# A change to a kernel

A Trainium2 kernel in raw Bass. Each change is traced through the code before it is run; then its result is given, and at the end why.

## The inputs

From the reference program:

~~~python
D_MODEL = 1024
BATCH = 1
SEQ = 128
DEPTH = 1
DEC_BATCH = 1
DEC_SEQ = 2048
PAST_LEN = 128
GRID_W = 64
D_MIX = D_MODEL
D_ATT = D_MIX // 2
D_CONV = D_MIX - D_ATT
HEAD_DIM = 64
V_DIM = 2 * HEAD_DIM
N_ATT_HEADS = D_ATT // V_DIM
CONV_W = 3
ROPE_FREQS = HEAD_DIM // 4
ROPE_BASE = 10000.0
Q_BLOCK = 128
EPS = 1e-6
SPLITS = (D_ATT, D_ATT, D_ATT, D_ATT, D_CONV, D_CONV, D_CONV, D_CONV)
D_IN = sum(SPLITS)
kernel_name = "hymba_diffattn_shortconv_dit_step"
_drawn_inputs = setup_inputs
def setup_inputs(seed: int = 0) -> dict:
    key = jax.random.key(seed)
    ks = jax.random.split(key, 20)
    f = jnp.float32
    nrm = lambda k, s, sc: jax.random.normal(k, s, f) * sc
    return {
        "x_prompt": nrm(ks[0], (BATCH, SEQ, D_MODEL), 1.0),
        "x_sample": nrm(ks[1], (DEC_BATCH, DEC_SEQ, D_MODEL), 1.0),
        "cache_k": nrm(ks[2], (DEC_BATCH, DEPTH, PAST_LEN, N_ATT_HEADS, 2, HEAD_DIM), 1.0),
        "cache_v": nrm(ks[3], (DEC_BATCH, DEPTH, PAST_LEN, N_ATT_HEADS, V_DIM), 1.0),
        "c": nrm(ks[4], (DEC_BATCH, D_MODEL), 1.0),
        "c_ctx": nrm(ks[5], (D_MODEL,), 1.0),
        "norm_w": 1.0 + nrm(ks[6], (DEPTH, D_MODEL), 0.02),
        "w_ada": nrm(ks[7], (DEPTH, D_MODEL, 3 * D_MODEL), 0.5 * D_MODEL ** -0.5),
        "b_ada": nrm(ks[8], (DEPTH, 3 * D_MODEL), 0.02),
        "w_in": nrm(ks[9], (DEPTH, D_MODEL, D_IN), D_MODEL ** -0.5),
        "q_norm_w": 1.0 + nrm(ks[10], (DEPTH, HEAD_DIM), 0.02),
        "k_norm_w": 1.0 + nrm(ks[11], (DEPTH, HEAD_DIM), 0.02),
        "lambda_q1": nrm(ks[12], (DEPTH, HEAD_DIM), 0.1),
        "lambda_k1": nrm(ks[13], (DEPTH, HEAD_DIM), 0.1),
        "lambda_q2": nrm(ks[14], (DEPTH, HEAD_DIM), 0.1),
        "lambda_k2": nrm(ks[15], (DEPTH, HEAD_DIM), 0.1),
        "subln_w": 1.0 + nrm(ks[16], (DEPTH, V_DIM), 0.02),
        "conv_w": nrm(ks[17], (DEPTH, CONV_W, D_CONV), CONV_W ** -0.5),
        "conv_b": nrm(ks[18], (DEPTH, D_CONV), 0.02),
        "w_out": nrm(ks[19], (DEPTH, D_MIX, D_MODEL), D_MIX ** -0.5),
    }
def setup_inputs(seed=0):
    import zlib
    import numpy as np
    out = dict(_drawn_inputs(seed))
    spreads = {}
    factors = {'cache_k': 8.0,
     'cache_v': 8.0,
     'norm_w': 2.843,
     'q_norm_w': 8.0,
     'k_norm_w': 2.739,
     'lambda_q1': 8.0,
     'lambda_k1': 4.597,
     'lambda_q2': 64.0,
     'lambda_k2': 8.0,
     'subln_w': 64.0,
     'conv_b': 26.682}
    for name, (base, spread) in spreads.items():
        noise = np.random.default_rng([zlib.crc32(name.encode()), seed]).standard_normal(out[name].shape)
        drawn = base * np.exp(spread * noise) if base else spread * noise
        out[name] = __import__('jax').numpy.asarray(drawn.astype(out[name].dtype))
    for name, factor in factors.items():
        out[name] = (out[name] * factor).astype(out[name].dtype)
    return out
~~~

## The kernel

This version passes the check below. Parts that the changes do not touch are left out, as marked.

~~~python
import math
from contextlib import ExitStack
import numpy as np
import concourse.bass as bass
from concourse import mybir
F32 = mybir.dt.float32
F32R = mybir.dt.float32r
ALU = mybir.AluOpType
ACT = mybir.ActivationFunctionType
AX = mybir.AxisListType
P = 128
D = 1024
DJ = D // P
SAMPLE, PROMPT, CACHE = 2048, 128, 128
T = SAMPLE + PROMPT
KEYS = SAMPLE + CACHE
KCOLS = KEYS + PROMPT
H = 4
HD = 64
N = 512
NG = -(-T // N)
GW = -(-T // (NG * 64)) * 64
GROUPS = [(g * GW, min(GW, T - g * GW)) for g in range(NG)]
TG = NG - 1
# ... lines 25 to 28 left out
KT = KEYS // P
# ... lines 30 to 36 left out
QT = SAMPLE // P
NORM_AT = {2: 0, 4: 1, 5: 2, 6: 3}
ITS = H * QT // 4
TGROUPS = [(0, 4), (4, 4), (8, 4), (12, 4), (16, 1)]
PIECES = [(0, 1024), (1024, SAMPLE), (SAMPLE, KEYS)]
PARTS = [(1, 1024, 1536), (1, 1536, SAMPLE), (2, SAMPLE, KEYS)]
S_COMB, S_TR, S_PV, S_OUT = 1, 2, 4, 6
# ... lines 44 to 49 stand in the diff
    eng.wait_ge(sem, value)
def hymba_layer(nc, a):
    spill = {}
    for name, shape in (("k", [H, 2, P, KCOLS]), ("q", [H, 2, P, T]), ("v", [H, P, TILES, P]),
                        ("ga", [H, P, T]), ("cv", [H, 2, P, T]), ("att", [H, P, T])):
        spill[name] = nc.dram_tensor(f"spill_{name}", shape, F32, kind="Internal").ap()
    ctx = ExitStack()
    with ctx:
        def sb(name, shape, dt=F32, c=ctx):
            return c.enter_context(nc.sbuf_tensor(name, shape, dt))
        def sem(name):
            return ctx.enter_context(nc.semaphore(name))
        ps = ctx.enter_context(nc.psum_tensor("ps", [P, 8, N], F32))
        cst = sb("cst", [P, 3, P])
        ident, ones, blk = cst[:, 0], cst[:, 1], cst[:, 2]
# ... lines 65 to 68 left out
        eps = sb("eps", [P, 1])
        sc = sb("sc", [P, DJ, 32])
# ... lines 71 to 76 left out
        mult = sb("mult", [P, DJ, 2])
# ... lines 78 to 85 left out
        with ExitStack() as actx:
# ... lines 87 to 94 left out
            with ExitStack() as qctx:
                sb("pad2", [P, 2, 2, DJ, P], F32, qctx)
                qx = sb("qx", [P, 8, N], F32, qctx)
            w = sb("w", [P, 5, 2, DJ, P], F32R, actx)
            raw = sb("raw", [P, 2, DJ, P], F32, actx)
            scr = sb("scr", [P, 8000], F32, actx)
        with ExitStack() as bctx:
            kb = sb("kb", [P, 2, 2, KEYS], F32R, bctx)
# ... lines 103 to 135 stand in the diff
        def xbuf(g):
            return xs[:, g % 2, :, 0:XGROUPS[g][1]]
        vhi, vlo = scr[:, 6656:7168], scr[:, 7168:7680]
        vout = [vhi, vlo]
        cosT, sinT = scr[:, 0:T], scr[:, T:2 * T]
        qsq, qhi, qlo = ([scr[:, 2 * T + (2 * i + b) * N:2 * T + (2 * i + b + 1) * N] for b in range(2)] for i in range(3))
        qrs, qzn, qt1, qt2 = ([qx[:, 2 * i + b] for b in range(2)] for i in range(4))
        sig = scr[:, 0:2 * N].rearrange("p (b n) -> p b n", b=2)
# ... lines 144 to 171 left out
        aux_stored = sem("aux_stored")
# ... lines 173 to 205 left out
        pr_v = sem("pr_v")
        pr_a = sem("pr_a")
        s_pair = sem("s_pair")
# ... lines 209 to 212 left out
        exp_done = sem("exp_done")
# ... lines 214 to 223 left out
        a_ready = sem("a_ready")
        a1_ready = sem("a1_ready")
        t_mm = sem("t_mm")
        t_act = sem("t_act")
        t_dve = sem("t_dve")
        pv_mm = sem("pv_mm")
        att_evac = sem("att_evac")
        att_stored = [sem(f"att_stored{i}") for i in range(2)]
        c_raw = [sem(f"c_raw{i}") for i in range(2)]
# ... lines 233 to 238 stand in the diff
        c_sum = sem("c_sum")
        c_std = sem("c_std")
        c_rs = sem("c_rs")
        c_y1 = sem("c_y1")
        c_y2 = sem("c_y2")
        c_hi = sem("c_hi")
        c_lo = sem("c_lo")
        o_mm = sem("o_mm")
        o_used = sem("o_used")
# ... lines 248 to 257 left out
        def f32(ap):
            return ap.bitcast(F32)
# ... lines 260 to 263 left out
        def trbank(g):
            cnt = TGROUPS[g][1]
            return ps[:, 5 + g % 2, 0:cnt * P] if g < 4 else ps[:, 4, 2 * P:(2 + cnt) * P]
        @block.sync
        def _(sp):
# ... lines 269 to 276 left out
            def load_gate(i):
                n0, cnt = GATES[i]
# ... lines 279 to 371 left out
            def load_prompt():
                for head in range(H):
                    for hl in range(2):
                        for ver in range(2):
                            half = HD * (hl ^ ver)
                            sp.dma_start(f32(qp[half:half + HD, ver, 2 * head:2 * head + 2]),
                                         spill["q"][head, hl, :, SAMPLE:T].rearrange("(m d) t -> d m t", m=2))\
                                .then_inc(s_p, 16)
                        sp.dma_start(f32(kp[HD * hl:HD * hl + HD, 2 * head:2 * head + 2]),
                                     spill["k"][head, hl, :, SAMPLE:T].rearrange("(m d) t -> d m t", m=2))\
                            .then_inc(s_p, 16)
                sp.dma_start(vp[:], spill["v"][:, :, TILES - 1].rearrange("h p e -> p h e")).then_inc(s_p, 16)
# ... lines 384 to 388 left out
            for f in range(H):
                c = CVC + CV * f
                for tg in range(NG):
# ... lines 392 to 402 left out
                    sp.dma_start(spill["ga"][f, :, c0:c0 + n], gs[:, 0:n]).then_inc(aux_stored, 16)
# ... lines 404 to 412 left out
            load_q(0, 0, 0)
            load_k(0)
            store_conv(H - 1, TG - 1)
            load_q(1, 0, P)
# ... lines 417 to 437 stand in the diff
                        sp.wait_ge(pv_mm, 4 * it - 1)
                        load_v(head, 0)
                    if it % 4 == 0 and head > 0 and t == 3:
                        sp.wait_ge(pv_mm, 4 * it)
# ... lines 442 to 484 stand in the diff
                    load_gates(tg + 1)
                    load_mix(tg + 1)
                    load_x(tg + 1)
                c0, n = GROUPS[tg]
                for o in range(DJ):
                    sp.wait_ge(o_used, DJ * tg + o + 1)
# ... lines 491 to 494 left out
        def _(pool):
            pool.memset(sc[:], 0.0).then_inc(sc_zero, 1)
            pool.memset(eps[:], EPS).then_inc(zr_ready, 1)
            pool.memset(lamc[:, 0:1], 1.0).then_inc(p_t1, 1)
            pool.wait_ge(s_rope, 16)
            def qk_unit(h, u, unit=True, lo=True):
                k = QK_UNITS * h + u
                b = u % 2
                if unit:
                    n = GROUPS[u % NG][1]
                    t1, t2 = qt1[b][:, 0:n], qt2[b][:, 0:n]
                    cols = slice(GROUPS[u % NG][0], GROUPS[u % NG][0] + n)
                    if u == NG + 1:
                        pool.wait_ge(aux_stored, 16 * (h + 2))
# ... lines 509 to 560 left out
        def _(pe):
# ... lines 562 to 647 left out
            with pe.Fori(0, H) as f:
                for tg in range(NG):
                    c0, n = GROUPS[tg]
                    for s in range(CV):
                        if tg == 0:
                            pe.wait_ge(w_lo, CVC + CV * f + s + 1)
                        pe.wait_ge(z_used, CV0 + CV_UNITS * f + CV * tg + s - 4)
                        passes(ps[:, (CV0 + s) % BANKS, 0:n], lambda l, j: w[:, CV_SLOT[s], l, j, :],
# ... lines 656 to 679 stand in the diff
                    pe.wait_ge(a1_ready, n + 1)
                if g == 1:
                    wait(pe, t_dve, n)
                else:
                    wait(pe, t_act, {0: 4 * n - 1, 2: 4 * n + 1, 3: 4 * n + 2, 4: 4 * n}[g])
                for i in range(cnt):
                    mm = pe.transpose(trbank(g)[:, i * P:(i + 1) * P], e0[:, t, (j0 + i) * P:(j0 + i + 1) * P], ident)
                mm.then_inc(t_mm, 1)
            def product(b, half, part):
# ... lines 689 to 695 stand in the diff
            def scores(it, t, out, m, k0, k1):
                for ver in range(2):
                    for c0 in range(k0, k1, N):
                        c1 = min(c0 + N, k1)
                        keys = kb[:, 0, m, c0:c1] if isinstance(it, int) else \
                            kb[:, bass.ds((it // 4) % 2, 1), m, c0:c1].rearrange("p o t -> p (o t)")
                        mm = pe.matmul(out[:, c0 - k0:c1 - k0], qb[:, t, ver, m], keys, start=(ver == 0), stop=(ver == 1))
                return mm
            def step(it, t, sc=True, tr=True, tr_last=True, pv=True):
                n = 4 * it + t
                for p in range(4):
                    if sc:
                        if p == 0:
                            pe.wait_ge(s_q[t], 64 * (it + 1))
                            if t == 0:
                                pe.wait_ge(s_k, 64 * (it // 4 + 1))
                        wait(pe, exp_done, 4 * n + p - 1)
                        pair = ps[:, 2 * (p % 2):2 * (p % 2) + 2, :].rearrange("p c n -> p (c n)")
                        scores(it, t, pair, p // 2, *PIECES[p % 2]).then_inc(s_pair, 1)
                    if p == 0 and tr_last:
                        if sc or n == NT:
                            pe.wait_ge(expc_done, n)
                        transposes(n - 1 - S_TR, (t - 1 - S_TR) % 4, 4)
                    if pv:
                        half = t % 2
                        b = t // 2
                        if p == 1 - half:
                            pe.wait_ge(s_v[half], (32 if half else 16) * ((it + 3) // 4))
                            if half == 0:
                                pe.wait_ge(t_act, 4 * (n - 3) + 3)
                                wait(pe, att_evac, 2 * it - (2 if t == 0 else 1))
                            else:
                                pe.wait_ge(t_act, 4 * (n - 3))
                                pe.wait_ge(t_dve, n - 3)
                        product(b, half, p)
                    if tr:
                        transposes(n - S_TR, (t - S_TR) % 4, p)
                    if sc and p == 1:
                        wait(pe, expc_done, n)
                        wait(pe, t_act, 4 * (n - S_TR))
                        scores(it, t, ps[:, 4, 0:P], 0, SAMPLE, KEYS)
                        scores(it, t, ps[:, 4, P:2 * P], 1, SAMPLE, KEYS).then_inc(s_ctx, 1)
            pe.wait_ge(z_used, ALL)
# ... lines 739 to 759 stand in the diff
                if half == 0:
                    if tg == 0:
# ... lines 762 to 781 stand in the diff
                        out_half(tg, o, 0)
                    out_half(tg, o, 1)
                    if o in NORM_AT and tg + 1 < NG:
                        csums(H * (tg + 1) + NORM_AT[o], GROUPS[tg + 1][1])
        @block.scalar
        def _(act):
            act.wait_ge(s_const, 48)
            act.wait_ge(sc_zero, 1)
            act.activation(sc[:, :, 0:2], c_in.rearrange("p (j v) -> p j v", v=2), ACT.Silu).then_inc(sc_ready, 1)
            act.wait_ge(lam_ch, 2)
            act.activation(lamt[:, 2:4], lamt[:, 0:2], ACT.Exp).then_inc(lam_e, 1)
            def w_split(c, buf, slot, ordinal):
                act.wait_ge(s_raw[buf], 16 * ordinal)
                act.activation(w[:, slot, 0], raw[:, buf], ACT.Copy).then_inc(w_hi, 1)
            def v_hi(t):
# ... lines 797 to 801 left out
                act.activation(vout[t % 2], ps[:, t % BANKS, :], ACT.Copy).then_inc(z_used, 1)
# ... lines 803 to 810 left out
            def gate_copy(i):
                n0, cnt = GATES[i]
# ... lines 813 to 912 left out
            with act.Fori(1, H - 1) as f:
                conv(f, False)
            conv(H - 1, True)
            def prompt_exp():
                act.wait_ge(pr_v, 2)
# ... lines 918 to 927 stand in the diff
            def wo_hi(n):
                act.wait_ge(c_raw[n % 2], 16 * (n // 2 + 1))
                act.activation(wo[:, n, 0], worw[:, n % 2], ACT.Copy).then_inc(c_whi, 1)
            def tr_act(n, t, g):
                j0, cnt = TGROUPS[g]
# ... lines 933 to 939 stand in the diff
                act.wait_ge(pv_mm, 4 * it + t - S_PV)
                wait(act, att_stored[pb], 16 * (it - (2 if t == 0 else 1)))
                act.activation(atto[:, pb], ps[:, 7, pb * 2 * P:(pb + 1) * 2 * P], ACT.Copy).then_inc(att_evac, 1)
            def att_store(it, t):
                pb = 1 if t == 0 else 0
                act.wait_ge(att_evac, 2 * it - (2 if t == 0 else 1))
                u = it - (2 if t == 0 else 1)
                q0 = (u % 4) * (4 * P) + pb * 2 * P
                if isinstance(it, int):
                    dst = spill["att"][u // 4, :, q0:q0 + 2 * P]
                else:
                    dst = spill["att"][bass.ds(u // 4, 1), :, bass.ds(q0, 2 * P)].rearrange("o p t -> (o p) t")
                act.dma_start(dst, atto[:, pb]).then_inc(att_stored[pb], 16)
            def scale_first(n, t):
# ... lines 954 to 960 stand in the diff
                    m, c = p // 2, p % 2
                    if out and p == 0:
                        att_out(it, t)
                    if sc and p == 3:
                        act.wait_ge(mxc_done, n + 1)
                        wait(act, a1_ready, n - 1)
                        for mc in range(2):
                            dst = e0[:, t] if mc == 0 else e1[:, b]
                            em = act.activation(dst[:, SAMPLE:KEYS], ps[:, 4, mc * P:(mc + 1) * P], ACT.Exp,
                                                bias=stt[:, b, 0, 3 * mc + 2:3 * mc + 3],
                                                accum_out=stt[:, b, 1, 3 * mc + 2:3 * mc + 3])
                        em.then_inc(expc_done, 1)
                    if sc:
                        act.wait_ge(mx_done, 4 * n + p + 1)
                        if p == 0:
                            wait(act, t_mm, 5 * (n - 3))
                        if p == 2:
                            wait(act, a_ready, n - 1)
                        dst = e0[:, t] if m == 0 else e1[:, b]
                        act.activation(dst[:, c * 1024:(c + 1) * 1024],
                                       ps[:, 2 * c:2 * c + 2, :].rearrange("p c n -> p (c n)"), ACT.Exp,
                                       bias=stt[:, b, 0, 3 * m + c:3 * m + c + 1],
                                       accum_out=stt[:, b, 1, 3 * m + c:3 * m + c + 1]).then_inc(exp_done, 1)
                    if p == 0 and tr_last:
                        tr_act(n - 1 - S_TR, (t - 1 - S_TR) % 4, 4)
                    if out and p == 0:
                        att_store(it, t)
                    if scale and p == 1:
# ... lines 989 to 1046 stand in the diff
                    if 1 <= h <= H:
                        root(tg, h - 1)
                    if h >= 2:
                        mix_hi(tg, h - 2)
        @block.vector
        def _(dve):
# ... lines 1053 to 1058 left out
            dve.tensor_scalar(sublns[:], subln, 1.0 - LAM_INIT, None, ALU.mult).then_inc(lam_ch, 1)
            dve.tensor_scalar(qks[:, 0:1], qk_w[:, 0:1], HD ** -0.5, None, ALU.mult).then_inc(lam_ch, 1)
# ... lines 1061 to 1064 left out
            dve.tensor_scalar(lamc[:, 1:2], lamt[:, 4:5], -LAM_INIT, None, ALU.add).then_inc(lam_ch, 1)
# ... lines 1066 to 1185 left out
            def conv(f, last):
# ... lines 1187 to 1190 left out
                for tg in range(NG):
# ... lines 1192 to 1202 left out
                    dve.tensor_tensor(g, z[2], g, ALU.mult).then_inc(z_used, 1)
# ... lines 1204 to 1218 left out
                    for tc in ([] if tg == 0 else [tg - 1] if tg < TG else [TG - 1, TG]):
                        conv_group(f, tc)
            conv(0, False)
            with dve.Fori(1, H - 1) as f:
                conv(f, False)
# ... lines 1224 to 1239 stand in the diff
                dve.tensor_tensor(stp[:, 3].rearrange("p (h m) -> p h m", m=2),
# ... lines 1241 to 1252 stand in the diff
            def tr_dve(n, t):
                j0, cnt = TGROUPS[3]
# ... lines 1255 to 1261 stand in the diff
                dve.wait_ge(e1a_done, n + 1)
                dve.scalar_tensor_tensor(e0[:, t, k0:k1], e0[:, t, k0:k1], stt[:, t % 2, 7, 0:1],
                                         e1[:, t % 2, k0:k1], ALU.mult, ALU.add).then_inc(a_ready, 1)
            def bc(x):
# ... lines 1266 to 1268 left out
            def step(it, t, sc=True, den=True, comb=True, tr_last=True):
                n = 4 * it + t
                b = t % 2
                for p in range(4):
                    m, c = p // 2, p % 2
                    if sc:
                        dve.wait_ge(s_pair, 4 * n + p + 1)
                        if p == 0:
                            wait(dve, coef_done, n - 1)
                        dve.tensor_reduce(stt[:, b, 0, 3 * m + c:3 * m + c + 1],
                                          ps[:, 2 * c:2 * c + 2, :].rearrange("p c n -> p (c n)"), AX.X, ALU.max,
                                          negate=True).then_inc(mx_done, 1)
                    if p == 0 and tr_last:
                        tr_dve(n - 1 - S_TR, (t - 1 - S_TR) % 4)
                    if p == 0 and den:
                        dve.wait_ge(f_done, n)
                        dve.tensor_tensor(stt[:, 1 - b, 4, :], stt[:, 1 - b, 3, :], stt[:, 1 - b, 1, :], ALU.mult)\
                            .then_inc(fz_done, 1)
                    if p == 0 and den:
                        dve.wait_ge(fz_done, n)
                        dve.tensor_reduce(stt[:, 1 - b, 5, 0:2], three(stt[:, 1 - b, 4, :]), AX.X, ALU.add)\
                            .then_inc(den_done, 1)
                    if p == 0 and den:
                        dve.wait_ge(den_done, n)
                        dve.reciprocal(stt[:, 1 - b, 6, 0:2], stt[:, 1 - b, 5, 0:2]).then_inc(rden_done, 1)
                    if p == 3 and sc:
                        dve.wait_ge(mxc_done, n + 1)
                        dve.wait_ge(mx_done, 4 * n + 4)
                        dve.tensor_reduce(stt[:, b, 5, 2:4], stt[:, b, 0, :].rearrange("p (m c) -> p m c", m=2), AX.X,
                                          ALU.min).then_inc(gm_done, 1)
                    if sc and p == 2:
                        dve.wait_ge(s_ctx, n + 1)
                        dve.tensor_reduce(stt[:, b, 0, 2:6:3], ps[:, 4, 0:2 * P].rearrange("p (m k) -> p m k", m=2), AX.X,
# ... lines 1302 to 1349 stand in the diff
                    k = DJ * tg + o
                    dve.wait_ge(o_mm, k + 1)
                    if o == 0:
                        dve.wait_ge(c_x[tg % 2], 16 * (tg // 2 + 1))
# ... lines 1354 to 1360 stand in the diff
                            norm(tg + 1, NORM_AT[o])
                        elif o == DJ - 1:
                            mix_lo(tg + 1, H - 1)
def _rope_tables():
# ... lines 1365 to 1372 left out
    for p in range(P):
        d = p % HD
        half, lower, i = d // 32, d % 32 < 16, d % 16
# ... lines 1376 to 1382 left out
def kernel(**inputs):
# ... lines 1384 to 1386 left out
    def cols(v):
        return np.ascontiguousarray(v.reshape(-1, P).T)
    tokens = np.concatenate([x["x_sample"][0], x["x_prompt"][0]], axis=0)
    xT = tokens.T.reshape(DJ, P, T).transpose(1, 0, 2)
# ... lines 1391 to 1397 left out
    small = np.concatenate([
        cols(x["norm_w"][0]), np.tile(x["q_norm_w"][0], 2)[:, None], np.tile(x["k_norm_w"][0], 2)[:, None],
# ... lines 1400 to 1431 left out
~~~

## The check

Each version is built for the chip and then run in the instruction-level simulator with its race detector on. The run must end, and the outputs must be finite and agree with the reference within bounds. A version can fail by a data race, a semaphore race, a deadlock, NaN or inf, wrong values, a read of memory that it has not written, or a refusal by the build. The simulator fills memory that was never written with NaN and refuses most reads of bytes that still belong to an earlier tile.

## Change 1, to the kernel above

~~~diff
--- before.py
+++ after.py
@@ -44,6 +44,7 @@
 GATES = [(0, 3), (3, 3), (6, 2)]
 G0 = T - 3 * P
 NT = H * QT
+WO0 = 5
 def wait(eng, sem, value):
     if isinstance(value, int) and value <= 0:
         return
@@ -103,33 +104,40 @@
             qb = sb("qb", [P, 4, 2, 2, P], F32R, bctx)
             e1 = sb("e1", [P, 2, KEYS], F32, bctx)
             e0 = sb("e0", [P, 4, KEYS], F32, bctx)
+            at = sb("at", [P, 2, KT, 2 * P], F32, bctx)
+            vb = sb("vb", [P, KT, P], F32, bctx)
+            atto = sb("atto", [P, 2, 2 * P], F32, bctx)
             stt = sb("stt", [P, 2, 8, 6], F32, bctx)
-            vb = sb("vb", [P, KT, P], F32, bctx)
-            sb("vpad", [P, KT, P], F32, bctx)
-            at = sb("at", [P, 2, 2, KT, 2 * P], F32, bctx)
-            atto = sb("atto", [P, 2, 2 * P], F32, bctx)
             stp = sb("stp", [P, 4, 2 * H], F32, bctx)
-            qp = sb("qp", [P, 2, 2 * H, P], F32R, bctx)
-            kp = sb("kp", [P, 2 * H, P], F32R, bctx)
-            vp = sb("vp", [P, H, P], F32, bctx)
-            ep = sb("ep", [P, 2 * H * P], F32, bctx)
-            ap_ = sb("ap", [P, H * P], F32, bctx)
-            atp = sb("atp", [P, H, P], F32, bctx)
-            pro = sb("pro", [P, H * P], F32, bctx)
-            sb("ppad", [P, 2 * H * P], F32, bctx)
+            worw = sb("worw", [P, 2, DJ, P], F32, bctx)
+            with ExitStack() as pctx:
+                qp = sb("qp", [P, 2, 2 * H, P], F32R, pctx)
+                kp = sb("kp", [P, 2 * H, P], F32R, pctx)
+                vp = sb("vp", [P, H, P], F32, pctx)
+                ep = sb("ep", [P, 2 * H * P], F32, pctx)
+                ap_ = sb("ap", [P, H * P], F32, pctx)
+                atp = sb("atp", [P, H, P], F32, pctx)
+                pro = sb("pro", [P, H * P], F32, pctx)
+            wo = sb("wo", [P, DJ, 2, DJ, P], F32R, bctx)
         with ExitStack() as cctx:
-            worw = sb("worw", [P, 2, DJ, P], F32, cctx)
             atr = sb("atr", [P, H, N], F32, cctx)
-            sb("pad0", [P, 2 * KEYS - 2 * DJ * P - H * N], F32, cctx)
-            wo = sb("wo", [P, DJ, 2, DJ, P], F32R, cctx)
+            csr = sb("csr", [P, 4, N], F32, cctx)
+            sb("pad0", [P, 2 * KEYS - 8 * N], F32, cctx)
+            mixc0 = sb("mixc0", [P, 2, H, N], F32R, cctx)
             gar = sb("gar", [P, H, N], F32, cctx)
+            sb("pad1", [P, 2 * KEYS + 16 * P - 12 * N], F32, cctx)
+            cy = sb("cy", [P, 2, N], F32, cctx)
+            sb("pad2a", [P, KEYS - 2 * N], F32, cctx)
             yo = sb("yo", [P, 4, N], F32, cctx)
-            csq = sb("csq", [P, 2, N], F32, cctx)
-            crs = sb("crs", [P, 2, N], F32, cctx)
-            cy = sb("cy", [P, 2, N], F32, cctx)
-            sb("pad1", [P, 352], F32, cctx)
-            mix = sb("mix", [P, 2, 2, DJ, N], F32R, cctx)
-            xr = sb("xr", [P, 2, DJ, N], F32, cctx)
+            sb("pad3", [P, KEYS - 4 * N], F32, cctx)
+            mixa0 = sb("mixa0", [P, 2, H, N], F32R, cctx)
+            sb("pad4", [P, 2 * KEYS - 8 * N], F32, cctx)
+            xr0 = sb("xr0", [P, DJ, N], F32, cctx)
+            sb("pad5", [P, 2 * KEYS - 8 * N], F32, cctx)
+            mixc1 = sb("mixc1", [P, 2, H, N], F32R, cctx)
+            mixa1 = sb("mixa1", [P, 2, H, N], F32R, cctx)
+            xr1 = sb("xr1", [P, DJ, N], F32, cctx)
+        mixc, mixa, xr = (mixc0, mixc1), (mixa0, mixa1), (xr0, xr1)
         xs = scr[:, 0:4096].rearrange("p (b j t) -> p b j t", b=2, j=DJ)
         xt = scr[:, 4096:6144].rearrange("p (i d) -> p i d", i=2)
         dg = scr[:, 6144:6656].rearrange("p (b i t) -> p b i t", b=2, i=2)
@@ -233,6 +241,7 @@
         c_whi = sem("c_whi")
         c_wlo = sem("c_wlo")
         c_at = sem("c_at")
+        c_ga = sem("c_ga")
         c_mix = [sem(f"c_mix{i}") for i in range(2)]
         c_x = [sem(f"c_x{i}") for i in range(2)]
         c_sq = sem("c_sq")
@@ -417,21 +426,42 @@
             load_q(2, 0, 2 * P)
             store_conv(H - 1, TG)
             load_q(3, 0, 3 * P)
+            load_prompt()
             load_v(0, 0)
             load_v(0, 1)
             sp.wait_ge(stored, 32 + 32 * H * NG)
             sp.wait_ge(aux_stored, 16 * (1 + H + H * NG))
-            load_prompt()
             def load_wo(n):
                 wait(sp, c_wlo, n - 1)
                 sp.dma_start(worw[:, n % 2], a["w_out"][n]).then_inc(c_raw[n % 2], 16)
+            def load_att(tg):
+                c0, n = GROUPS[tg]
+                wait(sp, c_lo, 4 * tg)
+                for i in range(2):
+                    sp.wait_ge(att_stored[i], 16 * (ITS - 4 + 1 if tg == 0 else ITS))
+                if tg == TG:
+                    sp.wait_ge(aux_stored, 16 * (1 + H + H * NG + 1))
+                sp.dma_start(atr[:, :, 0:n], spill["att"][:, :, c0:c0 + n].rearrange("h p t -> p h t")).then_inc(c_at, 16)
+            def load_gates(tg):
+                c0, n = GROUPS[tg]
+                sp.dma_start(gar[:, :, 0:n], spill["ga"][:, :, c0:c0 + n].rearrange("h p t -> p h t")).then_inc(c_ga, 16)
+            def load_mix(tg):
+                c0, n = GROUPS[tg]
+                par = tg % 2
+                wait(sp, o_mm, DJ * (tg - 1))
+                for hl in range(2):
+                    sp.dma_start(f32(mixc[par][:, hl, :, 0:n]),
+                                 spill["cv"][:, hl, :, c0:c0 + n].rearrange("f p t -> p f t")).then_inc(c_mix[par], 16)
+            def load_x(tg):
+                c0, n = GROUPS[tg]
+                par = tg % 2
+                wait(sp, o_used, DJ * (tg - 1))
+                sp.dma_start(xr[par][:, :, 0:n], a["xT"][:, :, c0:c0 + n]).then_inc(c_x[par], 16)
             for it in range(ITS):
                 head = it // 4
                 for t in range(4):
-                    sp.wait_ge(s_pair, 4 * (4 * it + t + 1))
-                    if it == 4 * (H - 1) and t == 0:
-                        load_wo(0)
-                        load_wo(1)
+                    n = 4 * it + t
+                    sp.wait_ge(s_pair, 4 * (n + 1))
                     if it % 4 == 0 and t == 0 and head + 1 < H:
                         load_k(head + 1)
                     if it % 4 == 0 and head > 0 and t == 2:
@@ -442,43 +472,19 @@
                         load_v(head, 1)
                     if it + 1 < ITS:
                         load_q(t, (it + 1) // 4, ((it + 1) % 4) * 4 * P + t * P)
-            def load_att(tg):
-                c0, n = GROUPS[tg]
-                wait(sp, c_lo, 4 * tg)
-                for i in range(2):
-                    sp.wait_ge(att_stored[i], 16 * (ITS - 4 + 1 if tg == 0 else ITS))
-                if tg == TG:
-                    sp.wait_ge(aux_stored, 16 * (1 + H + H * NG + 1))
-                sp.dma_start(atr[:, :, 0:n], spill["att"][:, :, c0:c0 + n].rearrange("h p t -> p h t")).then_inc(c_at, 16)
-            def load_gates(tg):
-                c0, n = GROUPS[tg]
-                sp.dma_start(gar[:, :, 0:n], spill["ga"][:, :, c0:c0 + n].rearrange("h p t -> p h t")).then_inc(c_at, 16)
-            def load_mix(tg):
-                c0, n = GROUPS[tg]
-                par = tg % 2
-                wait(sp, o_mm, DJ * (tg - 1))
-                for hl in range(2):
-                    sp.dma_start(f32(mix[:, par, hl, H:DJ, 0:n]),
-                                 spill["cv"][:, hl, :, c0:c0 + n].rearrange("f p t -> p f t")).then_inc(c_mix[par], 16)
-            def load_x(tg):
-                c0, n = GROUPS[tg]
-                par = tg % 2
-                wait(sp, o_used, DJ * (tg - 1))
-                sp.dma_start(xr[:, par, :, 0:n], a["xT"][:, :, c0:c0 + n]).then_inc(c_x[par], 16)
-            load_att(0)
-            for n in range(2, 6):
-                load_wo(n)
+                    if WO0 - 2 <= n < WO0 - 2 + DJ:
+                        load_wo(n - WO0 + 2)
+                    if n == NT - 4:
+                        load_att(0)
+            load_mix(0)
+            load_gates(0)
             sp.wait_ge(t_mm, 5 * NT)
-            load_gates(0)
-            sp.wait_ge(pv_mm, NT - 2)
-            load_mix(0)
-            load_wo(6)
-            load_wo(7)
+            load_x(0)
             sp.wait_ge(pv_mm, NT)
+            sp.wait_ge(c_wlo, DJ)
             sp.wait_ge(aux_stored, 16 * (1 + H + H * NG + 1))
             for i in range(2):
                 sp.wait_ge(att_stored[i], 16 * ITS)
-            load_x(0)
             for tg in range(NG):
                 if tg + 1 < NG:
                     load_att(tg + 1)
@@ -656,24 +662,25 @@
                                lambda r, j: hT[:, r, j, c0:c0 + n])
             def prompt_scores():
                 pe.wait_ge(s_p, 16 * (6 * H + 1))
-                pe.wait_ge(exp_done, 4 * NT)
                 for m in range(2 * H):
                     for ver in range(2):
-                        mm = pe.matmul(ps[:, m // 4, (m % 4) * P:(m % 4 + 1) * P], qp[:, ver, m], kp[:, m],
+                        mm = pe.matmul(ps[:, 5 + m // 4, (m % 4) * P:(m % 4 + 1) * P], qp[:, ver, m], kp[:, m],
                                        start=(ver == 0), stop=(ver == 1))
                 mm.then_inc(pr_mm, 1)
             def prompt_transposes():
                 pe.wait_ge(pr_v, 7)
                 for h in range(H):
-                    mm = pe.transpose(ps[:, 2, h * P:(h + 1) * P], ap_[:, h * P:(h + 1) * P], ident)
+                    mm = pe.transpose(ps[:, 7, h * P:(h + 1) * P], ap_[:, h * P:(h + 1) * P], ident)
                 mm.then_inc(pr_mm, 1)
             def prompt_product():
                 pe.wait_ge(pr_a, 2)
                 for h in range(H):
-                    mm = pe.matmul(ps[:, 3, h * P:(h + 1) * P], vp[:, h], atp[:, h], start=True, stop=True)
+                    mm = pe.matmul(ps[:, 7, h * P:(h + 1) * P], vp[:, h], atp[:, h], start=True, stop=True)
                 mm.then_inc(pr_mm, 1)
             def transposes(n, t, g):
                 j0, cnt = TGROUPS[g]
+                if isinstance(n, int) and n == 0 and g == 0:
+                    pe.wait_ge(pr_v, 2)
                 if g == 0:
                     pe.wait_ge(a_ready, n + 1)
                 if g == 2:
@@ -689,7 +696,7 @@
                 js = (range(0, 9), range(9, KT))[half]
                 cut = (0, 0, 1, 5, 9) if half == 0 else (0, 2, 4, 6, 8)
                 for i in range(cut[part], cut[part + 1]):
-                    mm = pe.matmul(ps[:, 7, b * 2 * P:(b + 1) * 2 * P], vb[:, js[i]], at[:, b, 0, js[i], :],
+                    mm = pe.matmul(ps[:, 7, b * 2 * P:(b + 1) * 2 * P], vb[:, js[i]], at[:, b, js[i], :],
                                    start=(half == 0 and i == 0), stop=(half == 1 and i == len(js) - 1))
                 if part == 3:
                     mm.then_inc(pv_mm, 1)
@@ -739,21 +746,32 @@
             for it in range(2):
                 for t in range(4):
                     n = 4 * it + t
+                    if n == S_PV:
+                        pe.wait_ge(pr_a, 3)
                     step(it, t, tr=n >= S_TR, tr_last=n > S_TR, pv=n >= S_PV)
+                    if n == 0:
+                        prompt_scores()
+                    if n == 2:
+                        prompt_transposes()
+                    if n == 3:
+                        prompt_product()
             with pe.Fori(2, ITS) as it:
                 for t in range(4):
                     step(it, t)
-            prompt_scores()
-            for n in range(NT, NT + S_PV):
-                step(n // 4, n % 4, sc=False, tr=n < NT + S_TR, tr_last=n <= NT + S_TR)
-                if n == NT + 2:
-                    prompt_transposes()
-                if n == NT + 3:
-                    prompt_product()
             def csums(k, n):
                 pe.wait_ge(c_sq, k + 1)
-                wait(pe, c_std, k - 1)
-                pe.matmul(ps[:, 6 + k % 2, 0:n], ones, csq[:, k % 2, 0:n], start=True, stop=True).then_inc(c_sum, 1)
+                if k < H:
+                    pe.wait_ge(exp_done, 4 * NT)
+                    bank = k
+                else:
+                    bank = 6 + k % 2
+                    if k == H:
+                        pe.wait_ge(t_dve, NT)
+                    elif k == H + 1:
+                        pe.wait_ge(att_evac, NT // 2)
+                    else:
+                        pe.wait_ge(c_std, k - 1)
+                pe.matmul(ps[:, bank, 0:n], ones, csr[:, k % 4, 0:n], start=True, stop=True).then_inc(c_sum, 1)
             def out_half(tg, o, half):
                 n = GROUPS[tg][1]
                 k = DJ * tg + o
@@ -762,20 +780,29 @@
                         pe.wait_ge(c_wlo, o + 1)
                     if o == 0:
                         pe.wait_ge(c_mix[tg % 2], 32 * (tg // 2 + 1))
-                    wait(pe, o_used, k - 3)
+                    if k < H:
+                        pe.wait_ge(c_std, k + 1)
+                    else:
+                        pe.wait_ge(o_used, k - 3)
                 elif o == 0:
                     pe.wait_ge(c_lo, H * (tg + 1))
-                js = range(H) if half else range(H, DJ)
+                part = (mixc, mixa)[half][tg % 2]
                 for i, (l, r) in enumerate(((0, 0), (0, 1), (1, 0))):
-                    for j in js:
-                        mm = pe.matmul(ps[:, k % 4, 0:n], wo[:, o, l, j], mix[:, tg % 2, r, j, 0:n],
-                                       start=(half == 0 and i == 0 and j == H),
+                    for j in range(H):
+                        mm = pe.matmul(ps[:, k % 4, 0:n], wo[:, o, l, j + H * (1 - half)], part[:, r, j, 0:n],
+                                       start=(half == 0 and i == 0 and j == 0),
                                        stop=(half == 1 and i == 2 and j == H - 1))
                 if half:
                     mm.then_inc(o_mm, 1)
+            step(ITS, 0, sc=False)
             for h in range(H):
                 csums(h, GROUPS[0][1])
-                out_half(0, h, 0)
+            step(ITS, 1, sc=False, tr=False)
+            for o in range(H):
+                out_half(0, o, 0)
+            step(ITS, 1, sc=False, tr_last=False, pv=False)
+            step(ITS, 2, sc=False, tr=False)
+            step(ITS, 3, sc=False, tr=False, tr_last=False)
             for tg in range(NG):
                 for o in range(DJ):
                     if tg > 0 or o >= H:
@@ -918,10 +945,10 @@
                 act.activation(ep[:], ep[:], ACT.Exp).then_inc(pr_a, 1)
             def prompt_hi():
                 act.wait_ge(pr_mm, 2)
-                act.activation(atp[:].rearrange("p h t -> p (h t)"), ps[:, 2, :], ACT.Copy).then_inc(pr_a, 1)
+                act.activation(atp[:].rearrange("p h t -> p (h t)"), ps[:, 7, :], ACT.Copy).then_inc(pr_a, 1)
             def prompt_out():
                 act.wait_ge(pr_mm, 3)
-                act.activation(pro[:], ps[:, 3, :], ACT.Copy).then_inc(pr_a, 1)
+                act.activation(pro[:], ps[:, 7, :], ACT.Copy).then_inc(pr_a, 1)
                 act.wait_ge(pr_a, 3)
                 act.dma_start(spill["att"][:, :, SAMPLE:T].rearrange("h p t -> p h t"),
                               pro[:].rearrange("p (h t) -> p h t", h=H)).then_inc(aux_stored, 16)
@@ -933,7 +960,7 @@
                 act.wait_ge(t_mm, 5 * n + g + 1)
                 if g == 0 and t % 2 == 0:
                     wait(act, pv_mm, n - 2)
-                act.activation(at[:, t // 2, 0, j0:j0 + cnt, (t % 2) * P:(t % 2 + 1) * P],
+                act.activation(at[:, t // 2, j0:j0 + cnt, (t % 2) * P:(t % 2 + 1) * P],
                                trbank(g).rearrange("p (j q) -> p j q", j=cnt), ACT.Copy).then_inc(t_act, 1)
             def att_out(it, t):
                 pb = 1 if t == 0 else 0
@@ -954,7 +981,7 @@
                 act.wait_ge(coef_done, n + 1)
                 act.activation(e1[:, t % 2, 0:1024], e1[:, t % 2, 0:1024], ACT.Copy,
                                scale=stt[:, t % 2, 7, 3:4]).then_inc(e1a_done, 1)
-            def step(it, t, sc=True, tr=True, tr_last=True, out=True, scale=True):
+            def step(it, t, sc=True, tr=True, tr_last=True, out=True, scale=True, after=False):
                 n = 4 * it + t
                 b = t % 2
                 for p in range(4):
@@ -989,58 +1016,58 @@
                         scale_first(n - 1, (t - 1) % 4)
                     if tr and p < 3:
                         tr_act(n - S_TR, (t - S_TR) % 4, p)
+                    if after and p == 0:
+                        for h in range(H):
+                            square(0, h)
                 if sc:
                     act.wait_ge(gm_done, n + 1)
                     for m in range(2):
                         fm = act.activation(stt[:, b, 3, 3 * m:3 * m + 3], stt[:, b, 0, 3 * m:3 * m + 3], ACT.Exp,
                                             scale=-1.0, bias=stt[:, b, 5, 2 + m:3 + m])
                     fm.then_inc(f_done, 1)
-            for it in range(3):
-                for t in range(4):
-                    n = 4 * it + t
-                    step(it, t, tr=n >= S_TR, tr_last=n > S_TR, out=n >= S_OUT and t % 2 == 0, scale=n >= 1)
-            with act.Fori(3, ITS) as it:
-                for t in range(4):
-                    step(it, t, out=t % 2 == 0)
-            for n in range(NT, NT + S_OUT - 1):
-                step(n // 4, n % 4, sc=False, tr=n < NT + S_TR, tr_last=n <= NT + S_TR,
-                     out=n % 2 == 0, scale=n == NT)
-                if n == NT:
-                    wo_hi(0)
-                    wo_hi(1)
-                    prompt_exp()
-                if n == NT + 2:
-                    act.wait_ge(a_ready, NT)
-                    act.wait_ge(a1_ready, NT)
-                    wo_hi(2)
-                    wo_hi(3)
-                if n == NT + 3:
-                    prompt_hi()
-                    act.wait_ge(t_mm, 5 * (NT - 1))
-                    for o in range(4, DJ):
-                        wo_hi(o)
-            prompt_out()
             def square(tg, h):
                 n = GROUPS[tg][1]
                 k = H * tg + h
                 if h == 0:
-                    act.wait_ge(c_at, 32 * (tg + 1))
-                wait(act, c_sum, k - 1)
-                act.activation(csq[:, k % 2, 0:n], atr[:, h, 0:n], ACT.Square).then_inc(c_sq, 1)
+                    act.wait_ge(c_at, 16 * (tg + 1))
+                wait(act, c_y1, k - 3)
+                act.activation(csr[:, k % 4, 0:n], atr[:, h, 0:n], ACT.Square).then_inc(c_sq, 1)
             def root(tg, h):
                 n = GROUPS[tg][1]
                 k = H * tg + h
                 act.wait_ge(c_sum, k + 1)
-                wait(act, c_y1, k - 1)
-                act.activation(crs[:, k % 2, 0:n], ps[:, 6 + k % 2, 0:n], ACT.Sqrt, scale=1.0 / P, bias=eps[:])\
+                bank = k if tg == 0 else 6 + k % 2
+                act.activation(csr[:, k % 4, 0:n], ps[:, bank, 0:n], ACT.Sqrt, scale=1.0 / P, bias=eps[:])\
                     .then_inc(c_std, 1)
             def mix_hi(tg, h):
                 n = GROUPS[tg][1]
                 k = H * tg + h
                 act.wait_ge(c_y2, k + 1)
                 wait(act, o_mm, DJ * (tg - 1))
-                act.activation(mix[:, tg % 2, 0, h, 0:n], cy[:, k % 2, 0:n], ACT.Copy).then_inc(c_hi, 1)
-            for tg in range(NG):
+                act.activation(mixa[tg % 2][:, 0, h, 0:n], cy[:, k % 2, 0:n], ACT.Copy).then_inc(c_hi, 1)
+            for it in range(4):
+                for t in range(4):
+                    n = 4 * it + t
+                    step(it, t, tr=n >= S_TR, tr_last=n > S_TR, out=n >= S_OUT and t % 2 == 0, scale=n >= 1)
+                    if n == 1:
+                        prompt_exp()
+                    if n == 3:
+                        prompt_hi()
+                        prompt_out()
+                    if n == 4:
+                        act.wait_ge(aux_stored, 16 * (1 + H + H * NG + 1))
+                    if WO0 <= n < WO0 + DJ:
+                        wo_hi(n - WO0)
+            with act.Fori(4, ITS) as it:
+                for t in range(4):
+                    step(it, t, out=t % 2 == 0)
+            step(ITS, 0, sc=False, after=True)
+            for h in range(H):
+                root(0, h)
+            step(ITS, 1, sc=False, out=False, scale=False)
+            step(ITS, 2, sc=False, tr=False, scale=False)
+            step(ITS + 1, 0, sc=False, tr=False, tr_last=False, scale=False)
+            for tg in range(1, NG):
                 for h in range(H + 2):
                     if h < H:
                         square(tg, h)
@@ -1224,16 +1251,20 @@
             conv(H - 1, True)
             def maps(x):
                 return x.rearrange("p (m t) -> p m t", m=2 * H)
+            scores_p = maps(ps[:, 5:7, :].rearrange("p c n -> p (c n)"))
             def wide(x):
                 return x.rearrange("p (m o) -> p m o", o=1).to_broadcast([P, 2 * H, P])
-            def prompt_maps():
-                scores_p = maps(ps[:, 0:2, :].rearrange("p c n -> p (c n)"))
+            eh = ep[:].rearrange("p (h m t) -> p h m t", h=H, m=2)
+            def prompt_max():
                 dve.wait_ge(pr_mm, 1)
                 dve.tensor_reduce(stp[:, 0], scores_p, AX.X, ALU.max).then_inc(pr_v, 1)
+            def prompt_shift():
                 dve.wait_ge(pr_v, 1)
                 dve.tensor_tensor(maps(ep[:]), scores_p, wide(stp[:, 0]), ALU.subtract).then_inc(pr_v, 1)
+            def prompt_den():
                 dve.wait_ge(pr_a, 1)
                 dve.tensor_reduce(stp[:, 1], maps(ep[:]), AX.X, ALU.add).then_inc(pr_v, 1)
+            def prompt_coef():
                 dve.wait_ge(pr_v, 3)
                 dve.reciprocal(stp[:, 2], stp[:, 1]).then_inc(pr_v, 1)
                 dve.wait_ge(pr_v, 4)
@@ -1241,12 +1272,15 @@
                                   stp[:, 2].rearrange("p (h m) -> p h m", m=2),
                                   lamc[:].rearrange("p (o m) -> p o m", o=1).to_broadcast([P, H, 2]), ALU.mult)\
                     .then_inc(pr_v, 1)
+            def prompt_scale():
                 dve.wait_ge(pr_v, 5)
                 dve.tensor_tensor(maps(ep[:]), maps(ep[:]), wide(stp[:, 3]), ALU.mult).then_inc(pr_v, 1)
+            def prompt_add():
                 dve.wait_ge(pr_v, 6)
-                eh = ep[:].rearrange("p (h m t) -> p h m t", h=H, m=2)
                 dve.tensor_tensor(ap_[:].rearrange("p (h t) -> p h t", h=H), eh[:, :, 0], eh[:, :, 1], ALU.add)\
                     .then_inc(pr_v, 1)
+            PROMPT_AT = {(1, 0): prompt_max, (1, 1): prompt_shift, (1, 3): prompt_den,
+                         (2, 0): prompt_coef, (2, 1): prompt_scale, (2, 2): prompt_add}
             def wo_lo(n):
                 dve.wait_ge(c_whi, n + 1)
                 dve.tensor_tensor(wo[:, n, 1], worw[:, n % 2], f32(wo[:, n, 0]), ALU.subtract).then_inc(c_wlo, 1)
@@ -1255,7 +1289,7 @@
                 dve.wait_ge(t_mm, 5 * n + 4)
                 if t % 2 == 0:
                     wait(dve, pv_mm, n - 2)
-                dve.tensor_copy(at[:, t // 2, 0, j0:j0 + cnt, (t % 2) * P:(t % 2 + 1) * P],
+                dve.tensor_copy(at[:, t // 2, j0:j0 + cnt, (t % 2) * P:(t % 2 + 1) * P],
                                 trbank(3).rearrange("p (j q) -> p j q", j=cnt)).then_inc(t_dve, 1)
             def combine(n, t):
                 k0, k1 = PIECES[0]
@@ -1302,48 +1336,52 @@
                                           ALU.max, negate=True).then_inc(mxc_done, 1)
                     if p == 2 and comb:
                         combine(n - S_COMB, (t - S_COMB) % 4)
-            for it in range(2):
-                for t in range(4):
-                    n = 4 * it + t
-                    step(it, t, den=n >= 1, comb=n >= S_COMB, tr_last=n > S_TR)
-            with dve.Fori(2, ITS) as it:
-                for t in range(4):
-                    step(it, t)
-            for n in range(NT, NT + S_TR + 2):
-                step(n // 4, n % 4, sc=False, den=n == NT, comb=n < NT + S_COMB, tr_last=n <= NT + S_TR)
-                if n == NT:
-                    wo_lo(0)
-                    wo_lo(1)
-                    prompt_maps()
-                if n == NT + 2:
-                    wo_lo(2)
-                    wo_lo(3)
-                if n == NT + 3:
-                    for o in range(4, DJ):
-                        wo_lo(o)
-            def norm(tg, h):
+                    if isinstance(n, int) and (n, p) in PROMPT_AT:
+                        PROMPT_AT[n, p]()
+            def norm(tg, h, mine=False):
                 n = GROUPS[tg][1]
                 k = H * tg + h
-                rs, y = crs[:, k % 2, 0:n], cy[:, k % 2, 0:n]
+                rs, y = csr[:, k % 4, 0:n], cy[:, k % 2, 0:n]
                 if h == 0:
-                    dve.wait_ge(c_at, 32 * (tg + 1))
+                    dve.wait_ge(c_at, 16 * (tg + 1))
                 dve.wait_ge(c_std, k + 1)
                 dve.reciprocal(rs, rs).then_inc(c_rs, 1)
                 dve.wait_ge(c_rs, k + 1)
                 dve.scalar_tensor_tensor(y, atr[:, h, 0:n], sublns[:], rs, ALU.mult, ALU.mult).then_inc(c_y1, 1)
-                if h > 0:
+                if h > 0 and not mine:
                     mix_lo(tg, h - 1)
+                if h == 0:
+                    dve.wait_ge(c_ga, 16 * (tg + 1))
                 dve.wait_ge(c_y1, k + 1)
                 dve.tensor_tensor(y, y, gar[:, h, 0:n], ALU.mult).then_inc(c_y2, 1)
+                if mine:
+                    dve.wait_ge(c_y2, k + 1)
+                    dve.tensor_copy(mixa[tg % 2][:, 0, h, 0:n], y).then_inc(c_hi, 1)
+                    mix_lo(tg, h)
             def mix_lo(tg, h):
                 n = GROUPS[tg][1]
                 k = H * tg + h
                 dve.wait_ge(c_hi, k + 1)
-                dve.tensor_tensor(mix[:, tg % 2, 1, h, 0:n], cy[:, k % 2, 0:n], f32(mix[:, tg % 2, 0, h, 0:n]),
+                dve.tensor_tensor(mixa[tg % 2][:, 1, h, 0:n], cy[:, k % 2, 0:n], f32(mixa[tg % 2][:, 0, h, 0:n]),
                                   ALU.subtract).then_inc(c_lo, 1)
-            for h in range(H):
-                norm(0, h)
-            mix_lo(0, H - 1)
+            for it in range(4):
+                for t in range(4):
+                    n = 4 * it + t
+                    step(it, t, den=n >= 1, comb=n >= S_COMB, tr_last=n > S_TR)
+                    if WO0 <= n < WO0 + DJ:
+                        wo_lo(n - WO0)
+            with dve.Fori(4, ITS) as it:
+                for t in range(4):
+                    step(it, t)
+            step(ITS, 0, sc=False)
+            step(ITS, 1, sc=False, den=False, comb=False)
+            dve.wait_ge(a1_ready, NT)
+            dve.wait_ge(t_mm, 5 * (NT - 2))
+            norm(0, 0, mine=True)
+            norm(0, 1, mine=True)
+            step(ITS, 2, sc=False, den=False, comb=False)
+            norm(0, 2, mine=True)
+            norm(0, 3, mine=True)
             for tg in range(NG):
                 c0, n = GROUPS[tg]
                 for o in range(DJ):
@@ -1354,7 +1392,7 @@
                     wait(dve, o_st[o % 4], 16 * (2 * tg + o // 4))
                     for v, cols in ((0, slice(0, n)),) if tg < TG else ((0, slice(0, SPLIT)), (1, slice(SPLIT, n))):
                         ym = dve.scalar_tensor_tensor(yo[:, o % 4, cols], ps[:, k % 4, cols], mod[:, 16 + o, v:v + 1],
-                                                      xr[:, tg % 2, o, cols], ALU.mult, ALU.add)
+                                                      xr[tg % 2][:, o, cols], ALU.mult, ALU.add)
                     ym.then_inc(o_used, 1)
                     if tg + 1 < NG:
                         if o in NORM_AT:
~~~

### Trace

1. Hunks in order.
 - `WO0 = 5`.
 - Phase-B layout: `at` loses a dimension, `worw` and `wo` join bctx, and the prompt buffers lie under `wo`. cctx is respread: `csr`, `mixc0/1`, `mixa0/1`, `xr0/1`.
 - New semaphore `c_ga`.
 - SP: `load_prompt()` goes above the `stored` and `aux_stored` waits. `load_wo` runs at n = 3..10, `load_att(0)` at n = 60, then the mix, gate and x loads.
 - PE: prompt work uses banks 5, 6, 7 after steps 0, 2, 3. `csums` uses banks 0..3 for k < 4. The tail is reordered.
 - Act: prompt work follows n = 1 and n = 3, with an `aux_stored` wait at n = 4. `wo_hi` runs at n = 5..12.
 - DVE: `PROMPT_AT`, `norm(..., mine=True)`, and `wo_lo` at n = 5..12.

2. Space, in floats from the start of bctx.
 - kb 0-8704, qb to 10752, e1 to 15104, e0 to 23808, at to 32512, vb to 34688.
 - atto to 35200, stt to 35296, stp to 35328, worw to 37376, wo to 53760.
 - The old bctx ended at 53376. Phase A holds w, raw and scr (20288) plus `hT`, indexed [2, DJ, T] = 34816 if its shape matches, so 55104. The peak stays in phase A, so the build has room.

3. Do prompt buffers collide with `wo`? qp is 37376-39424 (wo 0). kp, vp and half of ep lie in wo 1. The rest, up to pro at 43520, lies in wo 2. `wo_hi(0)` comes after n = 5, and Act has already passed `act.wait_ge(aux_stored, 16 * (1 + H + H * NG + 1))` after n = 4. That total includes the store out of `pro`, which follows pr_mm 3 and pr_a 3. Every prompt reader is finished.

4. Does the prompt chain deadlock?
 - PE issues scores after step 0. DVE does max at (1,0) and shift at (1,1), giving pr_v 2.
 - Act runs `prompt_exp` after step 1, which needs gm_done 2. DVE issues that at p = 3 ahead of `prompt_den`, so pr_a 1 arrives.
 - DVE reaches pr_v 3, 4, 5, 6, 7 by (2,2). PE transposes after step 2, Act runs `prompt_hi` (pr_a 2), PE does the product after step 3, and Act runs `prompt_out` (pr_a 3).
 - No cycle.

5. PSUM in that chain. Banks 5 and 6 are first reused by `transposes(0, ..., 0)` and `transposes(0, ..., 1)` in step 2, behind `pe.wait_ge(pr_v, 2)`. Bank 7 is rewritten by the product behind pr_a 2, and by the main product at n = 4 behind `pe.wait_ge(pr_a, 3)`. Each overwrite follows its last reader.

6. wo loads. `load_wo(2)` at n = 5 waits for c_wlo 1, given by `wo_lo(0)` after DVE step 5. The q for step 6 was loaded at n = 2. `load_wo(7)` at n = 10 waits for c_wlo 6, given after step 10. SP lags without starving PE.

7. The load moved up: what did the old waits order? `s_p` comes from SP loads of q, k and v. The final values `stored` 32+32*H*NG and `aux_stored` 16*(1+H+H*NG) look like conv hi/lo stores and ga stores, one `ga` store per (f, tg): `sp.dma_start(spill["ga"]...).then_inc(aux_stored, 16)`. The waits on the q/k stores are in lines left out, so that data ordering stays open. The new destinations 37376-40960 lie in w, whose readers are conv matmuls feeding the last conv stores.

8. Who else increments `aux_stored`? `prompt_out`: Act issues a DMA from `pro`, `.then_inc(aux_stored, 16)`. With NG = 5 and H = 4, SP waits for 16*25 = 400 and the prompt store raises the total to 416. Formerly `load_prompt()` stood after SP's wait, so s_p, pr_mm, pr_a and the prompt store all came after 400 had been seen.

9. Does anything still hold the prompt store behind that wait?
 - It needs s_p (issued before the wait), s_q and s_k for n = 0..3 (all four `load_q(..)` and `load_k(0)` before the wait), and z_used ALL.
 - `load_v` is also before it, and n = 0..3 do no main product. SP's later loads begin at n = 0 of the loop with k(1), and `load_wo` is first needed at n = 5.
 - Act's own total wait sits at n = 4, after the prompt store.
 - So Act can issue the prompt store while SP has not passed its 400 wait.

10. Can the count then be met wrongly? The last `ga` store (f = 3, tg = 4) may have outstanding shares while the prompt DMA adds up to 16. The Trainium skill's DMA page says completion is not FIFO, and that when DMAs in flight share one semaphore an intermediate threshold can pass before the earlier one has landed. HWDGE even writes 16-k at once. 400 can therefore be reached by different increments. z_used ALL shows that conv computed, not that its store landed. No printed line waits for the last ga store earlier; lines 384-416 are partly hidden. The later 416 wait protects the group-4 att load, but `load_gates(0)` rests first on the 400 wait.

11. Contrast with `att_stored`: SP waits for 16*13 while Act continues, but Act waits for the previous store of each `pb` before the next, so the increments are chained. Act has no such wait on `aux_stored` for the last `ga` store before the prompt store.

12. Phase-C overlays.
 - atr and csr lie in kb half 0, and head 3 uses half 1; `load_att(0)` follows s_pair of n = 60.
 - mixc0 (4352-8448) and gar (to 10496) cover kb half 1 and qb, loaded after s_pair 256.
 - cy (10752-11776) lies in e1[0]; DVE waits for a1_ready 64 after combine(63).
 - mixa0 (15104-19200) lies in e0[0..1]; DVE waits for `t_mm, 5 * (NT - 2)`.
 - xr0 (19456-23552) lies in e0[2..3] behind t_mm 320. mixc1, mixa1 and xr1 follow pv_mm 64 and c_wlo 8.
 - All are ordered.

13. Tail.
 - PE at n = 64 transposes 62 and multiplies 60. csums 0..3 take banks 0..3 behind exp_done 256, and `out_half` waits for c_std k+1. Transposes 63 follow, then products 62 and 63.
 - Act squares in `step(ITS, 0, after=True)`, then takes roots, then copies 63. c_mix and c_ga are issued before SP's wait for t_mm 320, so no cycle.
 - csums k = 4 waits for t_dve 64, k = 5 for att_evac 32. c_hi moves from DVE to Act through c_y2.

14. Weighing: overlays, banks and progress hold. The fault met first is SP's wait for 400 on `aux_stored`, now unordered with the prompt store's increment of the same semaphore, at the start of phase B. A hidden earlier wait on the last ga store could save it. The forecast is a semaphore race.

Verdict before the run: it fails with a semaphore race (chance of passing: 24 in 100).

### Result

The version passed the check. It also gave the right result on a Trainium2 chip.

## Why change 1 passed

A near version deadlocked:

~~~text
DeadlockException: Deadlock detected!
simulate(): machine quiescent with 13 timeline(s) still parked — deadlock:
  Core 0: PE waits for ACT, ACT waits for DVE, DVE waits for PE.
  The program has branches, so an instruction said to be still to come may never run.
  Core 0: PE is stuck at I-3568 (EventSemaphore, just before kernel.py:709): pr_a (Sem168) is 2 and must be >= 3. ACT I-6214 (Activation, kernel.py:951) would add 1, but comes 16 instructions after I-6187, where ACT is stuck.
[cut]
~~~

From that version to this one:

~~~diff
--- before.py
+++ after.py
@@ -1054,6 +1054,6 @@
                     if n == 3:
                         prompt_hi()
+                        prompt_out()
                     if n == 4:
-                        prompt_out()
                         act.wait_ge(aux_stored, 16 * (1 + H + H * NG + 1))
                     if WO0 <= n < WO0 + DJ:
~~~

The place most easily broken is the prompt chain, now threaded between the first steps. PE stops ahead of step 4 at `if n == S_PV:` / `pe.wait_ge(pr_a, 3)`, because the main product then overwrites bank 7. The third increment of `pr_a` is the Copy into `pro` in `prompt_out`. In this version Act issues it after step 3, under `if n == 3:`. Its inputs need only earlier work: `prompt_transposes` follows PE step 2, `prompt_hi` gives `pr_a` 2, and the product follows PE step 3. So 3 is reached before PE needs it.

The near version put `prompt_out()` under `if n == 4:`, behind Act's whole step 4. That step waits for `mx_done`, which DVE gives only after `s_pair` of step 4, which PE has not issued. The message shows exactly this: "pr_a (Sem168) is 2 and must be >= 3", with the adding Activation 16 instructions after the one where ACT is stuck, and PE, ACT and DVE in a ring. The printed diff moves only that call.

The deciding rule comes from the code and the message: each engine takes its stream in order, so an increment must not stand behind a wait that needs the waiter.

The trace in hindsight. Steps 8 to 10 and 14 carried the forecast. They took the prompt store's increment of `aux_stored` as free to meet SP's wait for 16*25 = 400. The count is right, and the Trainium skill does warn of DMAs in flight that share a semaphore. But step 10 admitted that it had not shown the last `ga` store still outstanding, and step 14 nonetheless ranked this as certain enough to forecast. The detector reported no such race; what orders the two is left unpinned here.

Step 4 closed with "No cycle" without placing `pe.wait_ge(pr_a, 3)` against Act's step 4. Step 5 quoted that wait only for bank 7. Comparing `if n == S_PV:` on PE with `if n == 3:` on Act would have shown the tight spot and that it holds.

Step 13 left out product 61, issued in `step(ITS, 1, sc=False, tr=False)` before `out_half`. The layout sums of steps 2, 3 and 12 recount correctly.

To carry over. When a side chain is threaded into a software-pipelined loop across engines, place each of its increments against the step before which another engine waits for it, and check that nothing ahead of the increment needs that later step.
